# A change to a kernel

A Trainium2 kernel in raw Bass. Each change is traced through the code before it is run; then its result is given, and at the end why.

## The inputs

From the reference program:

~~~python
D_MODEL = 1024
BATCH = 1
SEQ = 256
DEPTH = 1
CHUNK = 64
D_POOL = D_MODEL // 2
POOL_WINDOWS = (2, 4, 8, 16)
POOL_GROUPS = len(POOL_WINDOWS)
POOL_GROUP_DIM = D_POOL // POOL_GROUPS
D_CONV = D_MODEL // 2
CONV_WIDTH = 3
D_IN = D_POOL + 3 * D_CONV + 2 * D_MODEL
N_KEYS = 128
N_EXPERTS = N_KEYS * N_KEYS
PEER_HEADS = 8
PEER_QUERY_DIM = 256
PEER_HALF = PEER_QUERY_DIM // 2
PEER_TOPK = 16
PEER_TOKEN_BLOCK = 128
RMS_EPS = 1e-6
A_HEADS = 8
A_HEAD_DIM = 128
IDX_HEADS = 8
IDX_DIM = 64
TOPK_MAX = 256
Q_BLOCK = 128
REL_BUCKETS = 32
REL_MAX_DIST = 128
B_HEADS = 8
B_HEAD_DIM = D_MODEL // B_HEADS
B_CHUNK = 64
C_HEADS = 4
C_QK_DIM = 256
C_V_DIM = 512
C_CHUNK = 128
N_GROUPS = 4
EXPERTS_PER_GROUP = 8
N_EXPERTS_2 = N_GROUPS * EXPERTS_PER_GROUP
EXPERT_TOPK = 2
D_EXPERT = 512
EPS = 1e-6
A_WIDTH = A_HEADS * A_HEAD_DIM
B_WIDTH = B_HEADS * B_HEAD_DIM
C_QK_WIDTH = C_HEADS * C_QK_DIM
C_V_WIDTH = C_HEADS * C_V_DIM
N_IN = sum(IN_SPLITS)
_drawn_inputs = setup_inputs
def setup_inputs(seed=0):
    out = dict(first_inputs(seed))
    for name, value in second_inputs(seed + 1).items():
        if name != "x":
            out[name + "_2"] = value
    return out
def setup_inputs(seed=0):
    import zlib
    import numpy as np
    out = dict(_drawn_inputs(seed))
    spreads = {}
    factors = {'pool_scale': 2.871,
     'rel_bias_2': 2.79,
     'norm2_g_2': 3.129,
     'hgrn_norm_g_2': 8.0,
     'router_group_b_2': 8.0,
     'router_expert_b_2': 8.0}
    for name, (base, spread) in spreads.items():
        noise = np.random.default_rng([zlib.crc32(name.encode()), seed]).standard_normal(out[name].shape)
        drawn = base * np.exp(spread * noise) if base else spread * noise
        out[name] = jnp.asarray(drawn.astype(out[name].dtype))
    for name, factor in factors.items():
        out[name] = (out[name] * factor).astype(out[name].dtype)
    return out
~~~

## The kernel

This version passes the check below. Parts that the changes do not touch are left out, as marked.

~~~python
from contextlib import ExitStack
import numpy as np
import concourse.bass as bass
from concourse import mybir
F32 = mybir.dt.float32
F32R = mybir.dt.float32r
U32 = mybir.dt.uint32
I32 = mybir.dt.int32
ALU = mybir.AluOpType
ACT = mybir.ActivationFunctionType
AX = mybir.AxisListType
P = 128
RING = 6
HALF = 2048
PARTS = 4
# ... lines 16 to 24 left out
class Queue:
# ... lines 26 to 28 left out
    def wait(self, *tokens):
        for t in tokens:
# ... lines 31 to 36 left out
            if self.met.get(sem.name, 0) < value:
                self.met[sem.name] = value
                self.ops.append(lambda e, s=sem, v=value: e.wait_ge(s, v))
    def last(self):
        return (self.sem, self.count) if self.count else None
    def do(self, fn, *tokens):
        if self.linked:
            self.wait(self.last())
        self.wait(*tokens)
        self.count += 1
        self.ops.append(lambda e: fn(e).then_inc(self.sem, 1))
        return (self.sem, self.count)
    def plain(self, fn, *tokens):
        self.wait(*tokens)
        self.ops.append(fn)
    def dma(self, group, fn, *tokens):
        self.wait(*tokens)
        group.count += 16
        self.ops.append(lambda e: fn(e).then_inc(group.sem, 16))
# ... lines 56 to 59 left out
class Chunk:
    def __init__(self, n, src, sems):
        self.n, self.src, self.slot = n, src, n % RING
        self.tok = (sems[n % RING], 16 * (n // RING + 1))
        self.done = None
class Bank:
    def __init__(self, ap):
        self.ap, self.free = ap, None
class Part:
    def __init__(self, chunk, view, eng):
        self.chunk, self.view, self.eng = chunk, view, eng
class Splitter:
    def __init__(self, T, A, chunk, bufs):
        self.T, self.A, self.chunk, self.bufs = T, A, chunk, bufs
        self.free = [None] * len(bufs)
        self.parts, self.taken, self.made = [], 0, 0
    def expect(self, srcs, engines, cut):
        for src in srcs:
            c = self.chunk(src)
            c.done = []
# ... lines 80 to 85 stand in the diff
    def ahead(self, n):
        while self.made < min(n, len(self.parts)):
            self.split(self.made)
            self.made += 1
    def take(self):
        n = self.taken
        self.taken += 1
        self.ahead(n + PARTS)
        return self.parts[n]
    def split(self, n):
# ... lines 96 to 102 stand in the diff
                         self.free[i])
        p.chunk.done += [a, p.tok]
    def give(self, p, token):
        self.free[self.parts.index(p) % PARTS] = token
def free_dims(ap, *dims):
    return bass.AP(tensor=ap.tensor, offset=ap.offset, ap=[list(ap.ap[0])] + [list(d) for d in dims])
def build(nc, a, out):
    ctx = ExitStack()
    with ctx:
# ... lines 112 to 117 left out
        grow = [sb(f"g{i}", 1024) for i in range(4)]
        cid = sb("cid", 144)
        st = sb("st", 64)
        banks = [Bank(ctx.enter_context(nc.psum_tensor(f"ps{i}", [P, 512], F32))[:, :]) for i in range(8)]
        mod_d = nc.dram_tensor("mod_scratch", [6, 1024], F32, kind="Internal").ap()
        rr_d = nc.dram_tensor("rr_scratch", [8, 512], F32, kind="Internal").ap()
        ring_sems = [sem(f"s_ring{i}") for i in range(RING)]
        V = Queue(sem("s_dve"), True)
        A = Queue(sem("s_act"), True)
        G = Queue(sem("s_pool"), True)
        T = Queue(sem("s_pe"), False)
# ... lines 129 to 131 left out
        def chunk(src):
            c = Chunk(len(chunks), src, ring_sems)
            chunks.append(c)
            c.ap = ring[c.slot][:, :]
            return c
        def halves(src):
            return [src[:, 0:HALF], src[:, HALF:2 * HALF]]
        def pair(src, n):
            return [src[2 * n], src[2 * n + 1]]
        usable = list(range(8))
        turn = [0]
        def bank():
            b = banks[usable[turn[0] % len(usable)]]
            turn[0] += 1
            return b
        scopes = [ExitStack()]
        names = [0]
        def ar(n, dt=F32):
            names[0] += 1
            return scopes[-1].enter_context(nc.sbuf_tensor(f"t{names[0]}", [P, n], dt))[:, :]
        def inner():
            scopes.append(ExitStack())
        def leave():
            scopes.pop().close()
        def barrier():
            toks = [q.last() for q in (T, A, V, G)]
            for q in (T, A, V, G):
                q.wait(*toks)
            return toks
        def split_bufs():
            return [(ar(1024, F32R), ar(1024, F32R)) for _ in range(PARTS)]
        def r3(ap, n):
            return ap.rearrange("p (a b) -> p a b", a=n)
        def mm(o, l, r, start, stop):
            return lambda e: e.matmul(o, l, r, start=start, stop=stop)
# ... lines 167 to 174 left out
        t_x0 = row_load(A, g_x, 0, a["g_mix"][0, :])
# ... lines 176 to 178 left out
        pgw = ar(512)
        invc = ar(1024)
        pcs = ar(4)
# ... lines 182 to 192 left out
        def rmsnorm(src, g, dst, junk, cols, *toks, tiles=(0, 1)):
            first, end = tiles[0], tiles[-1] + 1
            ss, (ms, sq, r, t) = st[:, 0:2], (st[:, 2 * i + first:2 * i + end] for i in range(1, 5))
            for tt in tiles:
                s = A.do(lambda e, tt=tt: e.activation(junk, src[:, tt, :], ACT.Square,
                                                       accum_out=ss[:, tt:tt + 1]), *toks)
            m = V.do(lambda e: e.tensor_scalar(ms, ss[:, first:end], 1.0 / cols, 1e-6, ALU.mult, ALU.add), s)
            s = A.do(lambda e: e.activation(sq, ms, ACT.Sqrt), m)
            inv_sqrt(r, sq, ms, t, s)
            for tt in tiles:
                k = V.do(lambda e, tt=tt: e.scalar_tensor_tensor(
                    out=dst[:, tt, :], in0=src[:, tt, :], scalar=st[:, 6 + tt:7 + tt], in1=g,
                    op0=ALU.mult, op1=ALU.mult), *toks)
            return k
# ... lines 207 to 216 left out
        def transposes(src, dst, nk, *toks):
            got = []
# ... lines 219 to 233 left out
        def transposes_split(src, hi, lo, nk, *toks):
            got = []
            for kp in range(nk // 2):
                b = bank()
                for kk in range(2):
                    for tt in range(2):
                        o = b.ap[:, kk * 256 + tt * 128:kk * 256 + tt * 128 + 128]
                        i = src[:, tt, (2 * kp + kk) * 128:(2 * kp + kk + 1) * 128]
                        f = (lambda e, o=o, i=i: e.transpose(o, i, ident))
                        if kk and tt:
                            t = T.do(f, *toks)
                        else:
                            T.plain(f, b.free, *toks)
                h, l, ps = hi[:, 2 * kp:2 * kp + 2, :], lo[:, 2 * kp:2 * kp + 2, :], r3(b.ap, 2)
                k = A.do(lambda e, h=h, ps=ps: e.activation(h, ps, ACT.Copy), t)
                b.free = V.do(lambda e, h=h, l=l, ps=ps: e.tensor_tensor(l, ps, h.bitcast(F32), ALU.subtract), k)
                got.append(b.free)
            return got[-1]
        def proj_t(sp, rhs, evac, *toks):
            xh, xl = rhs
            for half in range(2):
                b = bank()
                for j in range(2):
                    p = sp.take()
                    o = b.ap[:, j * 256:j * 256 + 256]
                    for k in range(8):
                        T.plain(mm(o, p.lo[:, k, :], xh[:, k, :], k == 0, False), p.tok, b.free, *toks)
                    for k in range(8):
                        T.plain(mm(o, p.hi[:, k, :], xl[:, k, :], False, False))
                    for k in range(8):
                        f = mm(o, p.hi[:, k, :], xh[:, k, :], False, k == 7)
# ... lines 265 to 268 left out
                    sp.give(p, t)
                    if j == 1:
                        b.free = evac(half, b.ap, t)
                    yield
        def proj_n(sp, lhs, evac, *toks):
            xh, xl = lhs
            bs = [bank(), bank()]
            for q in range(4):
                p = sp.take()
                ts = []
                for tt in range(2):
                    rows = slice(tt * 128, tt * 128 + 128)
                    for kk in range(2):
                        k, w = 2 * q + kk, slice(kk * 512, kk * 512 + 512)
                        T.plain(mm(bs[tt].ap, xh[:, k, rows], p.hi[:, w], k == 0, False), p.tok, bs[tt].free, *toks)
                        T.plain(mm(bs[tt].ap, xl[:, k, rows], p.hi[:, w], False, False))
                        f = mm(bs[tt].ap, xh[:, k, rows], p.lo[:, w], False, k == 7)
                        if kk == 1:
                            ts.append(T.do(f))
                        else:
                            T.plain(f)
                sp.give(p, ts[1])
                if q == 3:
                    for tt in range(2):
                        bs[tt].free = evac(tt, bs[tt].ap, ts[tt])
                yield
        def go(gen, beside=lambda: None):
            for _ in gen:
                beside()
        hT = (r3(ar(2048, F32R), 8), r3(ar(2048, F32R), 8))
        hN_f = ar(2048)
        hN = r3(hN_f, 2)
# ... lines 301 to 307 stand in the diff
        sp = Splitter(T, A, chunk, split_bufs())
        msum = [ar(512) for _ in range(2)]
        modr = [ar(512) for _ in range(2)]
        c_ada = []
        def ada_chunks(n):
            return [chunk(src) for src in halves(a["ada_w_2"][n])]
        c_ada = []
# ... lines 315 to 330 stand in the diff
        t_om = [None, None]
        def modulation(first, c_ada, msum, modr, adab, *toks):
            t_am = [None, None]
            ended = []
            def summed(n, i):
                b = bank()
                T.plain(mm(b.ap[0:1, :], one, msum[i], True, False), c_ada[n - first][1].done, b.free, t_ones)
                t_am[i] = T.do(mm(b.ap[0:1, :], ident[0:12, n:n + 1], adab[0:12, :], False, True), *toks)
                return b
            def stored(n, i, b):
                b.free = A.do(lambda e: e.activation(modr[i][0:1, :], b.ap[0:1, :], ACT.Copy), t_am[i], t_om[i])
                t_om[i] = A.dma(g_md[i], lambda e: e.dma_start(
                    mod_d[n // 2:n // 2 + 1, n % 2 * 512:n % 2 * 512 + 512], modr[i][0:1, :]), b.free)
            for n, cs_ in enumerate(c_ada, first):
                i = n % 2
                for k in range(8):
                    c = cs_[k // 4]
                    w = r3(c.ap, 4)[:, k % 4, :]
                    if k == 0:
                        V.do(lambda e, i=i, w=w: e.tensor_scalar(msum[i], w, csg[:, 0:1], None, ALU.mult),
                             c.tok, t_cs, t_am[i], *toks)
                    else:
                        c.done = V.do(lambda e, i=i, w=w, k=k: e.scalar_tensor_tensor(
                            out=msum[i], in0=w, scalar=csg[:, k:k + 1], in1=msum[i], op0=ALU.mult, op1=ALU.add), c.tok)
                    if n > first and k == 3:
                        ended.append(summed(n - 1, 1 - i))
                    if n > first and k == 6:
# ... lines 358 to 365 left out
        def pour(n=2):
            for _ in range(n):
                next(ada, None)
        pre = {}
        for name, dst, off in (("p", pp[0], 16), ("c", cu, 2), ("b", zb, 0), ("v", zv, 0)):
            def evac(half, ps, t, dst=dst, off=off, name=name):
                k = copy_out(1, dst[:, 2 * half:2 * half + 2, off:off + 256], r3(ps, 2), t)
                pre.setdefault(name, []).append(k)
                return k
            go(proj_t(sp, hT, evac, ht), pour)
        for lv in range(4):
            d = 1 << lv
            lo = 2 * d - 1
            V.do(lambda e, lv=lv, d=d, lo=lo: e.tensor_tensor(
                pp[lv + 1][:, :, lo:272], pp[lv][:, lv > 0:, lo:272], pp[lv][:, lv > 0:, lo - d:272 - d], ALU.add),
                pre["p"], z1)
# ... lines 382 to 403 stand in the diff
            for k in (1, 2):
# ... lines 405 to 411 stand in the diff
            def make():
                for n in range(2):
                    def evac(half, ps, t, n=n):
                        k = A.do(lambda e: e.activation(dst[:, 4 * n + 2 * half:4 * n + 2 * half + 2, :], r3(ps, 2),
                                                        ACT.Sigmoid), t, free)
                        got.append(k)
# ... lines 418 to 452 stand in the diff
            for n in range(2):
                b = bank()
                for k in range(8):
                    c = c_wo[n][k // 4]
                    f = mm(b.ap, mT[:, k, tt * 128:tt * 128 + 128], r3(c.ap, 4)[:, k % 4, :], k == 0, k == 7)
                    T.wait(c.tok, b.free, t_m)
                    if k % 4 == 3:
                        c.done = t = T.do(f)
                    else:
                        T.plain(f)
                xs = x[:, tt, n * 512:n * 512 + 512]
                b.free = V.do(lambda e, b=b, xs=xs: e.tensor_tensor(xs, xs, b.ap, ALU.add), t)
            t_h2 = rmsnorm(x, grow[1][:, :], r3(hold, 2), pf_f, 1024, V.last(), tiles=(tt,))
# ... lines 466 to 470 left out
        hN = r3(hold, 2)
# ... lines 472 to 475 left out
        S = S_f.rearrange("p (t h k) -> p t h k", t=2, h=16)
# ... lines 477 to 487 left out
        ab = [ar(256) for _ in range(2)]
# ... lines 489 to 492 left out
        hT = (r3(ar(2048, F32R), 8), r3(ar(2048, F32R), 8))
        rb, ohb, rrs = ar(8), ar(512), ar(512)
        sp = Splitter(T, A, chunk, split_bufs())
        sk_f = ar(2048)
        for n in range(4):
            sp.expect(pair(a["w_q"], n), [G], "cols")
# ... lines 499 to 504 left out
        ht = transposes_split(hN, hT[0], hT[1], 8, t_h2)
# ... lines 506 to 510 left out
        def picks(tt, q):
            o, first = tt * 256 + 64 * q, tt * 128 + 32 * q
            fr = slice(first, first + 32)
# ... lines 514 to 549 left out
        def softmax(tt, q):
            first = tt * 128 + 32 * q
# ... lines 552 to 595 left out
        b.free = t_bt = A.do(lambda e, b=b: e.activation(rrs[0:8, :], b.ap[0:8, :], ACT.Copy), t)
# ... lines 597 to 624 left out
        got = {}
# ... lines 626 to 641 left out
        def add_picks(tt):
            for n in range(2):
                xs, b = x[:, tt, n * 512:n * 512 + 512], sums[tt][n]
                b.free = V.do(lambda e, b=b, xs=xs: e.tensor_tensor(xs, xs, b.ap, ALU.add), t_sum[tt])
        sums = [[bank(), bank()] for _ in range(2)]
        free = {bk: bk.free for bks in sums for bk in bks}
# ... lines 648 to 654 left out
        for c0 in range(0, 256, 2):
# ... lines 656 to 663 left out
            k = V.do(lambda e, c0=c0: e.tensor_tensor(wts[:, c0:c0 + 2], wts[:, c0:c0 + 2], act[:, c0:c0 + 2], ALU.mult),
                     got["act", c0])
            for col in range(c0, c0 + 2):
                s, i, tt = got[col][0], col % 4, col // 128
                d = A.do(lambda e, i=i, col=col: e.activation(diag[i], ident, ACT.Copy, scale=wts[:, col:col + 1]),
# ... lines 669 to 672 left out
            if c0 % 128 == 126:
                t_sum[c0 // 128] = T.last()
# ... lines 675 to 683 left out
        hT = (r3(ar(2048, F32R), 8), r3(ar(2048, F32R), 8))
        mT = r3(ar(2048), 8)
        sg = r3(hold, 8)
        rel = ar(512)
        tmp = r3(rel, 2)
        sp = Splitter(T, A, chunk, split_bufs())
        def run_t(dst, n, toks_out, fn=ACT.Copy):
            def evac(half, ps, t):
                d = dst[:, 4 * n + 2 * half:4 * n + 2 * half + 2, :]
                k = A.do(lambda e: e.activation(d, r3(ps, 2), fn), t)
                toks_out.append(k)
                return k
            return proj_t(sp, hT, evac, ht)
        def run_n(dst, n, toks_out):
            def evac(tt, ps, t):
                d = dst[:, tt, n * 512:n * 512 + 512]
                k = A.do(lambda e: e.activation(d, ps, ACT.Copy), t)
                toks_out.append(k)
                return k
            return proj_n(sp, hT, evac, ht)
        def run_silu(dst, toks_out, free, fix=None):
            def evac(tt, ps, t):
                d = dst[tt]
                k = A.do(lambda e: e.activation(d, ps, ACT.Sigmoid), t, free)
                k = V.do(lambda e: e.tensor_tensor(d, d, ps, ALU.mult), k)
                k2 = V.do(lambda e: e.tensor_tensor(r3(d, 4), r3(d, 4), fix, ALU.mult)) if fix is not None else k
                toks_out.append(k2)
                return k
            return proj_n(sp, hT, evac, ht)
        def wire(names):
            raw = {}
            for name in names:
                kind, src = name[0], name[1]
                if kind == "t":
# ... lines 718 to 723 stand in the diff
        GV, GG = [G, V], [G]
        wa, wb, wc = a["w_branch_a_2"], a["w_branch_b_2"], a["w_branch_c_2"]
        def t_(eng, *ns):
            return [("t", pair(w2, n), eng) for n in ns]
        def n_(eng, *ns):
            return [("n", pair(w2, n), eng) for n in ns]
        raw = wire(t_([V], 4) + t_(GG, 0, 1, 2, 3) + n_(GG, 5, 6) + t_(GG, 27) + t_(GV, 28)
                   + [("raw", [wa[n] for n in range(4)], "a")]
# ... lines 732 to 750 stand in the diff
        aq, ak = r3(aq_f, 8), r3(ak_f, 8)
        iq = r3(ar(1024), 4)
        ikE, ikO = ar(256), ar(256)
        iw = r3(ar(16), 2)
        bias = [r3(ar(8 * 128), 8), r3(ar(8 * 256), 8)]
        Ls = [ar(8 * 128), ar(8 * 256)]
        sc = [ar(128), ar(256)]
        sc2 = [ar(128), ar(256)]
# ... lines 759 to 767 left out
        ht = transposes_split(r3(hold, 2), hT[0], hT[1], 8, t_hold)
        z1 = G.do(lambda e: e.memset(ikE, 0.0))
        z2 = G.do(lambda e: e.memset(ikO, 0.0))
        g_rev = group("rev")
        t_aq, t_av, t_iq, t_oa = [], [], [], []
# ... lines 773 to 779 left out
        k = A.do(lambda e: e.activation(wsh, wsm, ACT.Copy), t_ga)
        t_ws = V.do(lambda e: e.tensor_tensor(wsl, wsm, wsh.bitcast(F32), ALU.subtract), k)
        go(run_t(aq, 0, t_aq))
        w3h, w3l = r3(wsh, 8), r3(wsl, 8)
        b = bank()
        for k in range(8):
            o = b.ap[:, 0:256]
            T.plain(mm(o, w3h[:, k, 0:128], hT[0][:, k, :], k == 0, False), t_ws, b.free)
            T.plain(mm(o, w3h[:, k, 0:128], hT[1][:, k, :], False, False))
            f = mm(o, w3l[:, k, 0:128], hT[0][:, k, :], False, k == 7)
# ... lines 790 to 793 left out
        A.do(lambda e, b=b: e.activation(ikE[0:64, :], b.ap[0:64, 0:256], ACT.Copy), t, z1)
        b.free = t_ik = A.do(lambda e, b=b: e.activation(ikO[64:128, :], b.ap[64:128, 0:256], ACT.Copy), t, z2)
        b = bank()
        iwT = sc2[1][0:8, :]
        for k in range(8):
            o = b.ap[0:8, 0:256]
            T.plain(mm(o, w3h[:, k, 128:136], hT[0][:, k, :], k == 0, False), b.free)
            T.plain(mm(o, w3h[:, k, 128:136], hT[1][:, k, :], False, False))
            f = mm(o, w3l[:, k, 128:136], hT[0][:, k, :], False, k == 7)
# ... lines 803 to 806 left out
        b.free = t = A.do(lambda e, b=b: e.activation(iwT, b.ap[0:8, 0:256], ACT.Copy, scale=IDX_SCALE), t)
        b = bank()
        T.plain(mm(b.ap[:, 0:8], iwT[:, 0:128], ident[0:8, 0:8], True, True), b.free, t)
        t = T.do(mm(b.ap[:, 8:16], iwT[:, 128:256], ident[0:8, 0:8], True, True))
        b.free = t_iw = V.do(lambda e, b=b: e.tensor_copy(iw, r3(b.ap[:, 0:16], 2)), t)
# ... lines 812 to 851 left out
        for tt in range(2):
            hs = 4 >> tt
            for hq in range(8 // hs):
                b = bank()
                bs = bias[tt][:, hq * hs:hq * hs + hs, :]
# ... lines 857 to 863 left out
        for tt in range(2):
            n = 128 * (tt + 1)
            qs = slice(tt * 128, tt * 128 + 128)
            L3 = r3(Ls[tt], 8)
            for hp in range(4):
                b = bank()
# ... lines 870 to 883 left out
            t_L = V.do(lambda e, L3=L3, n=n, tt=tt: e.tensor_tensor(
                L3, L3, free_dims(mx[:, 24 * tt:24 * tt + 8], [1, 8], [0, n]), ALU.subtract))
        t_lg = T.last()
        t_sm = {}
        t_sg, make_a = gates(sp, sg, None, ht)
# ... lines 889 to 899 left out
        oaT = r3(ak_f, 8)
        for tt in range(2):
            L3 = r3(Ls[tt], 8)
            t_pt = []
            for s in range(tt + 1):
                for hq in range(2):
                    b = bank()
# ... lines 907 to 914 left out
                    t_pt.append(b.free)
            for hq in range(2):
                b = bank()
                for j in range(4):
                    h = 4 * hq + j
                    for s in range(tt + 1):
                        f = mm(b.ap[:, j * 128:j * 128 + 128], av[:, s, h * 128:h * 128 + 128], PT[tt][s][:, h, :],
                               s == 0, s == tt)
                        if j == 3 and s == tt:
                            t = T.do(f)
                        else:
# ... lines 926 to 932 stand in the diff
        bq, bk, bb, E, Gt = (ar(2048) for _ in range(5))
        bl = Gt
        bi, bg = r3(ar(2048), 2), r3(ar(2048), 2)
        acc = ar(2048)
        accx = E[:, 0:1024]
        masks = ar(8 * 128).bitcast(I32)
        lbt = ar(40)
# ... lines 940 to 949 left out
        G.do(lambda e, E=E: e.memset(E, 1.0))
        t_rm = G.do(lambda e, E=E: e.memset(free_dims(E, [64, 32]), 0.0))
        t_az = G.do(lambda e, acc=acc: e.memset(acc, 0.0))
        V.do(lambda e: e.tensor_tensor(lbt[:, 8:16], lbt[:, 0:8], lbt[:, 0:8], ALU.subtract), t_gb)
        k = A.do(lambda e: e.activation(lbt[:, 16:24], lbt[:, 8:16], ACT.Exp), V.last())
        V.do(lambda e: e.reciprocal(lbt[:, 24:32], lbt[:, 16:24]), k)
        V.do(lambda e: e.tensor_tensor(lbt[:, 24:32], lbt[:, 24:32], lbt[:, 16:24], ALU.mult))
        V.do(lambda e: e.tensor_tensor(lbt[:, 24:32], lbt[:, 24:32], lbt[:, 24:32], ALU.subtract))
# ... lines 958 to 961 left out
        V.do(lambda e, bk=bk: e.tensor_tensor(b3(bk), b3(bk), om_b, ALU.mult), t_bf)
        V.do(lambda e, bk=bk: e.tensor_tensor(b3(bk), b3(bk), lb_b, ALU.add))
        t_f = V.do(lambda e, bl=bl, bk=bk: e.tensor_scalar(bl, bk, 2.0 ** -63, None, ALU.max))
        V.do(lambda e, bk=bk: e.tensor_scalar(bk, bk, -1.0, 1.0, ALU.mult, ALU.add))
# ... lines 966 to 968 left out
        t_b = V.do(lambda e, bb=bb, E=E, bl=bl: e.tensor_tensor_scan(bb, E, bl, 0.0, ALU.mult, ALU.add), k, t_rm)
        go(run_t(b3(bq), 1, t_bq))
        G3, acc3 = b3(Gt), r3(acc, 16)
        t_sg, make_b = gates(sp, sg, t_m, ht)
# ... lines 973 to 979 left out
        def fill(n):
            for _ in range(n):
# ... lines 982 to 986 left out
        def products(hf, lhs, rhs, *toks):
            bs = []
            for q in range(2 * hf, 2 * hf + 2):
                b = bank()
                for j in range(4):
                    h, half = (4 * q + j) // 2, j % 2
# ... lines 993 to 1043 left out
        V.do(lambda e: e.tensor_tensor(E4[:, :, 0, :], free_dims(bls[:, 0:8], [1, 8], [0, 64]), B4[:, :, 0, :], ALU.subtract), A.last())
        V.do(lambda e: e.tensor_tensor(E4[:, :, 1, :], v8(lastc(1)), B4[:, :, 1, :], ALU.subtract))
# ... lines 1046 to 1050 left out
        V.do(lambda e, E=E, Gt=Gt, bk=bk: e.tensor_tensor(hv(Gt, 0), hv(E, 0), hv(bk, 0), ALU.mult), k, t_mm)
# ... lines 1052 to 1054 left out
        for q in range(2):
            b = bank()
# ... lines 1057 to 1064 left out
            t_ax.append(b.free)
        oN = r3(bq, 2)
        sqj = bk
        t_fin = [T.last(), V.last()]
        bg_f = bg.rearrange("p a b -> p (a b)")
        k = A.do(lambda e, Gt=Gt: e.activation(Gt, bg_f, ACT.Sigmoid), t_fin, t_bg)
        V.do(lambda e, Gt=Gt: e.tensor_tensor(bg_f, bg_f, Gt, ALU.mult), k)
        V.do(lambda e: e.tensor_tensor(r3(bg_f, 16), r3(bg_f, 16), free_dims(hg, [0, 16], [1, 128]), ALU.mult), t_gb)
        t_on = []
        for tt in range(2):
            for q in range(2):
                b = bank()
                for j in range(4):
                    h = 4 * q + j
                    o = b.ap[:, j * 128:j * 128 + 128]
                    v = slice(h * 128, h * 128 + 128)
# ... lines 1081 to 1088 left out
                t_on.append(b.free)
        V.do(lambda e, sqj=sqj, bq=bq: e.tensor_tensor(sqj, bq, bq, ALU.mult), t_on)
        h_ss, h_ms, h_sq, h_r, h_t = (sst[:, 16 * i:16 * i + 16] for i in range(5))
        V.do(lambda e, sqj=sqj: e.tensor_reduce(h_ss, r3(sqj, 16), AX.X, ALU.add))
        t_e = V.do(lambda e: e.tensor_scalar(h_ms, h_ss, 1.0 / 128, 1e-6, ALU.mult, ALU.add))
        for _ in filler:
            pass
        k = A.do(lambda e: e.activation(h_sq, h_ms, ACT.Sqrt), t_e)
        inv_sqrt(h_r, h_sq, h_ms, h_t, k)
        V.do(lambda e, bq=bq: e.tensor_tensor(r3(bq, 16), r3(bq, 16), free_dims(h_r, [1, 16], [0, 128]), ALU.mult))
# ... lines 1099 to 1105 stand in the diff
        cq, ck_ = ar(2048), ar(2048)
        ocT = r3(ar(16 * 256), 16)
        rt1, rt2 = ar(1024), ar(1024)
        at0, at1 = r3(ar(1024), 4), r3(ar(512), 4)
        cv = [r3(ar(1024), 2) for _ in range(2)]
        cg = [r3(ar(1024), 2) for _ in range(2)]
        oc = [r3(rt1, 2), r3(rt2, 2)]
        tab = ar(1536)
# ... lines 1114 to 1122 left out
        for src in (cq, ck_):
# ... lines 1124 to 1131 left out
            V.do(lambda e, s0=s0: e.tensor_tensor(s0, u0, s0, ALU.subtract))
            V.do(lambda e, s1=s1: e.tensor_tensor(s1, s1, cosb, ALU.mult))
            t_rot.append(V.do(lambda e, s1=s1: e.tensor_tensor(s1, s1, u1, ALU.add)))
# ... lines 1135 to 1137 left out
        t_oc = []
        turned = None
        t_cv, t_cg = {}, {}
        def values(h):
            i = h % 2
            t_cv[h], t_cg[h] = [], []
            def evac_v(tt, ps, t):
                k = A.do(lambda e, o=cv[i][:, tt, :]: e.activation(o, ps, ACT.Copy), t, cv_free[i])
                t_cv[h].append(k)
                return k
            go(proj_n(sp, hT, evac_v))
            go(run_silu([cg[i][:, tt, :] for tt in range(2)], t_cg[h], cg_free[i]))
        values(0)
        for h in range(4):
            b = bank()
# ... lines 1153 to 1164 left out
            t_at.append(b.free)
        for h in range(4):
# ... lines 1167 to 1169 left out
            bs = []
            for tt in range(2):
                b = bank()
# ... lines 1173 to 1177 left out
                k = A.do(lambda e, b=b, tt=tt: e.activation(sjunk, b.ap[:, :], ACT.Square,
                                                            accum_out=cst_[:, tt:tt + 1]), t, V.last())
                bs.append(b)
            cv_free[i] = t
            ms, sq, r_, t_ = (cst_[:, 8 * q:8 * q + 2] for q in range(1, 5))
            k = V.do(lambda e, ms=ms: e.tensor_scalar(ms, cst_[:, 0:2], 1.0 / 512, 1e-6, ALU.mult, ALU.add), k)
            k = A.do(lambda e, ms=ms, sq=sq: e.activation(sq, ms, ACT.Sqrt), k)
            inv_sqrt(r_, sq, ms, t_, k)
            for tt in range(2):
                bs[tt].free = k = V.do(lambda e, tt=tt, i=i, b=bs[tt], r_=r_: e.scalar_tensor_tensor(
                    out=oc[i][:, tt, :], in0=b.ap[:, :], scalar=r_[:, tt:tt + 1], in1=cg[i][:, tt, :],
                    op0=ALU.mult, op1=ALU.mult), oc_free[i], t_cg[h])
            cg_free[i] = k
            t_oc += transposes(oc[i], ocT[:, 4 * h:4 * h + 4, :], 4, k)
# ... lines 1192 to 1198 stand in the diff
                b = bank()
                for k in range(8):
                    c = raw["o"][2 * n + k // 4]
                    f = mm(b.ap, mT[:, k, tt * 128:tt * 128 + 128], r3(c.ap, 4)[:, k % 4, :], k == 0, k == 7)
                    T.wait(c.tok, b.free, t_m)
                    if k % 4 == 3:
                        c.done = t = T.do(f)
                    else:
                        T.plain(f)
                xs = x[:, tt, n * 512:n * 512 + 512]
                b.free = V.do(lambda e, b=b, n=n: e.tensor_tensor(
                    rel, b.ap, grow[0][:, n * 512:n * 512 + 512], ALU.mult), t, t_gt1)
                V.do(lambda e, xs=xs: e.tensor_tensor(xs, xs, rel, ALU.add))
            rmsnorm(x, grow[1][:, :], hN, rt1, 1024, V.last(), tiles=(tt,))
            t_hn = V.do(lambda e, tt=tt: e.tensor_tensor(hN[:, tt, :], hN[:, tt, :], grow[2][:, :], ALU.add), t_sh)
        t_g2 = row_load(A, g_r[0], 0, mod_d[5, :], V.last())
        leave()
        toks = barrier()
        leave()
        inner()
        hT = r3(ar(2048), 8)
# ... lines 1220 to 1233 left out
        sgb = [ar(512) for _ in range(2)]
        hge = [ar(512) for _ in range(2)]
        hgT = [(r3(ar(512, F32R), 4), r3(ar(512, F32R), 4)) for _ in range(2)]
        bufs = split_bufs()
        yg = [ar(1024) for _ in range(2)]
# ... lines 1239 to 1245 left out
        ht = transposes(hN, hT, 8, t_hn)
        def weights(T, A, chunk, engines, at_first):
            sp = Splitter(T, A, chunk, bufs)
            for src, ex in ([("eg", 0), ("eu", 0)] + [(src, ex + (src != "ed")) for ex in range(32)
                                                      for src in ("eg", "eu", "ed") if ex + (src != "ed") < 32]):
                sp.expect(halves(a[src][ex]), engines if sp.parts else at_first, "rows")
            sp.ahead(PARTS)
            return sp
        sp = weights(T, A, chunk, [V], [G])
        b = bank()
# ... lines 1256 to 1264 left out
        b.free = V.do(lambda e, b=b: e.tensor_tensor(lg3, r3(b.ap[:, 0:72], 2), free_dims(rbb, [0, 2], [1, 36]), ALU.add), t, t_go)
# ... lines 1266 to 1287 left out
        V.do(lambda e, b=b: e.tensor_scalar(pos[:, 0:8], b.ap[:, 0:8], 1.0, None, ALU.add), t)
        V.do(lambda e: e.tensor_tensor(pos[:, 0:8], pos[:, 0:8], sc4[:, 16:24], ALU.mult))
        V.do(lambda e: e.tensor_scalar(pos[:, 0:8], pos[:, 0:8], -1.0, None, ALU.add))
        b.free = V.do(lambda e, b=b: e.tensor_reduce(cnt[:, 0:1], b.ap[:, 8:12], AX.X, ALU.max))
# ... lines 1292 to 1330 left out
        def experts(T, V, A, sp, first):
            done = {}
# ... lines 1333 to 1377 left out
            def up(ex, between):
                g = ex // 8
                hb, sb_ = hge[ex % 2], sgb[ex % 2]
                got = []
# ... lines 1382 to 1416 left out
                b.free = done["hT", ex] = V.do(lambda e, b=b: e.tensor_tensor(
                    hl, r3(b.ap, 4), hh.bitcast(F32), ALU.subtract), k, done.get(("d", ex - 2)))
# ... lines 1419 to 1442 left out
            def back(g):
                for tt in range(2):
                    for n in range(2):
# ... lines 1446 to 1449 left out
                        xs = x[:, tt, n * 512:n * 512 + 512]
# ... lines 1451 to 1465 left out
        for p in range(1, 256 // CAP):
# ... lines 1467 to 1470 left out
            sems2 = [sem(f"s_ring{i}_{p}") for i in range(RING)]
# ... lines 1472 to 1483 left out
            for q in (T2, V2, A2):
                q.wait(T2.last(), V2.last(), A2.last())
# ... lines 1486 to 1504 left out
        def load(e, cs, before):
            for c in cs:
                if c.n >= RING:
                    done = cs[c.n - RING].done
# ... lines 1509 to 1513 left out
                e.dma_start(c.ap, c.src).then_inc(c.tok[0], 16)
        @block.sync
        def _(e):
# ... lines 1517 to 1522 left out
        def _(e):
            run(e, T.ops)
        @block.vector
        def _(e):
            run(e, V.ops)
        @block.scalar
        def _(e):
            run(e, A.ops)
        @block.gpsimd
        def _(e):
            run(e, G.ops)
def constants():
# ... lines 1535 to 1540 left out
    c[:, C_COS:C_COS + 256] = np.cos(ang)
    c[:, C_SIN:C_SIN + 256] = np.sin(ang)
    s, t = np.arange(128)[:, None], np.arange(256)[None, :]
    for h in range(4):
        g = np.log(1.0 - 2.0 ** (-5.0 - h))
        d = np.where(t >= s, np.exp((t - s) * g), 0.0) * (256.0 ** -0.5)
        c[:, C_DEC + h * 256:C_DEC + h * 256 + 256] = d
    for g, w in enumerate((2, 4, 8, 16)):
        c[:, C_INV + g * 256:C_INV + g * 256 + 256] = 1.0 / np.minimum(np.arange(256) + 1, w)
    rel = np.maximum(255 - np.arange(512), 0)
    relf = np.maximum(rel, 1).astype(np.float32)
    large = 16 + (np.log(relf / np.float32(16)) / np.float32(np.log(8.0)) * np.float32(16)).astype(np.int32)
    bucket = np.where(rel < 16, rel, np.minimum(large, 31))
    c[bucket, C_OH + np.arange(512)] = 1.0
    c[:, C_OH + 512:C_OH + 640] = np.eye(128)[::-1]
    c[:, C_MOE:C_MOE + 128] = np.arange(128)
    c[:, C_MOE + 128:C_MOE + 256] = np.triu(np.ones((128, 128)), 1)
    c[:, C_MOE + 256:C_MOE + 384] = 1.0
    m = np.zeros((P, 8, 128), np.int32)
    s, t = np.arange(128)[:, None], np.arange(128)[None, :]
# ... lines 1561 to 1564 left out
    return c, m.reshape(P, 1024)
def kernel(**inputs):
    import concourse.bacc as bacc
    from concourse.bass_utils import run_bass_kernel_spmd
    i = {k: np.asarray(v) for k, v in inputs.items()}
    def cols(w, cw=512):
        k, n = w.shape
        return w.reshape(k // 128, 128, n // cw, cw).transpose(2, 1, 0, 3).reshape(n // cw, 128, -1)
    def rows(w):
        k, n = w.shape
        return w.reshape(k // 128, 128, n).transpose(1, 0, 2).reshape(128, -1)
    w2 = i["w_in_2"][0]
    offs = np.cumsum([0, 1024, 1024, 1024, 512, 64, 8] + [1024] * 4 + [1024, 1024, 2048, 2048] + [1024] * 3)
    aq, ak, av, iq, ik, iw, bq, bf, bi, bg, cq, ck, cv, cg, ga, gb, gc = (
        w2[:, offs[n]:offs[n + 1]] for n in range(17))
    pairs = lambda w: w.reshape(1024, 4, 128, 2).transpose(0, 1, 3, 2).reshape(1024, 1024)
    big = np.concatenate([aq, ak, iq, av, bq, bf, bi, bg, pairs(cq), pairs(ck), cv, cg, ga, gb, gc], axis=1)
    big = np.concatenate([
        cols(big[:, n * 512:n * 512 + 512], 256) if n not in (5, 6, 11, 12, 13, 14, *range(19, 27))
        else rows(big[:, n * 512:n * 512 + 512]).reshape(128, 2, 2048).transpose(1, 0, 2) for n in range(33)])
    wc = i["w_branch_c_2"][0]
    cst, masks = constants()
    arrays = {
        "x": i["x"], "cst": cst, "masks": masks,
        "g_mix": i["g_mix"], "g_ffn": i["g_ffn"], "g_final": i["g_final"],
        "w_in": cols(i["w_in"][0], 256),
        "pgw": i["pool_group_w"][0].transpose(1, 0, 2).reshape(128, 512),
        "pcs": i["pool_scale"][0].reshape(4, 128).T,
        "cvw": i["conv_w"][0].reshape(3, 4, 128).transpose(2, 0, 1).reshape(128, 12),
        "wbp": cols(i["w_branch_pool"][0]), "wbc": cols(i["w_branch_conv"][0]),
        "w_out": cols(i["w_out"][0]), "w_q": cols(i["w_q"][0], 256),
        "skT": i["sub_keys"][0].transpose(3, 0, 1, 2).reshape(128, 2048),
        "expert_uv": np.concatenate([i["expert_u"][0], i["expert_v"][0]], axis=1),
        "c_2": i["c_2"].reshape(8, 128).T, "ada_w_2": cols(i["ada_w_2"][0]), "ada_b_2": i["ada_b_2"],
        "norm1_g_2": i["norm1_g_2"], "norm2_g_2": i["norm2_g_2"], "final_norm_g_2": i["final_norm_g_2"],
        "w_in_2": big, "w_small": rows(np.concatenate([ik, ik, iw], axis=1)),
# ... lines 1601 to 1607 stand in the diff
        "eg": i["expert_w_gate_2"][0].reshape(32, 8, 128, 512).transpose(0, 2, 1, 3).reshape(32, 128, 4096),
        "eu": i["expert_w_up_2"][0].reshape(32, 8, 128, 512).transpose(0, 2, 1, 3).reshape(32, 128, 4096),
        "ed": i["expert_w_down_2"][0].reshape(32, 4, 128, 1024).transpose(0, 2, 1, 3).reshape(32, 128, 4096),
    }
    nc = bacc.Bacc("TRN2", target_bir_lowering=False, num_devices=1)
    feed, aps = {}, {}
    for name, v in arrays.items():
        feed["in_" + name] = np.ascontiguousarray(v)
        aps[name] = nc.dram_tensor("in_" + name, v.shape, mybir.dt.from_np(v.dtype), kind="ExternalInput").ap()
    out = nc.dram_tensor("out_0", (1, 256, 1024), F32, kind="ExternalOutput").ap()
# ... lines 1618 to 1620 left out
~~~

## The check

Each version is built for the chip and then run in the instruction-level simulator with its race detector on. The run must end, and the outputs must be finite and agree with the reference within bounds. A version can fail by a data race, a semaphore race, a deadlock, NaN or inf, wrong values, a read of memory that it has not written, or a refusal by the build. The simulator fills memory that was never written with NaN and refuses most reads of bytes that still belong to an earlier tile.

## Change 1, to the kernel above

~~~diff
--- before.py
+++ after.py
@@ -80,6 +80,8 @@
             for q in range(2):
                 if cut == "cols":
                     v = c.ap.rearrange("p (k n) -> p k n", k=8)[:, :, q * 128:q * 128 + 128]
+                elif cut == "wide":
+                    v = c.ap.rearrange("p (k n) -> p k n", k=4)[:, :, q * 256:q * 256 + 256]
                 else:
                     v = c.ap[:, q * 1024:q * 1024 + 1024]
                 self.parts.append(Part(c, v, engines[len(self.parts) % len(engines)]))
@@ -96,7 +98,7 @@
         p, i = self.parts[n], n % PARTS
         hi, lo = self.bufs[i]
         if p.view.ndim == 3:
-            hi, lo = (t.rearrange("p (k n) -> p k n", k=8) for t in (hi, lo))
+            hi, lo = (t.rearrange("p (k n) -> p k n", k=p.view.shape[1]) for t in (hi, lo))
         p.hi, p.lo = hi, lo
         a = self.A.do(lambda e: e.activation(hi, p.view, ACT.Copy), p.chunk.tok, self.free[i])
         p.tok = p.eng.do(lambda e: e.tensor_tensor(lo, p.view, hi.bitcast(F32), ALU.subtract), a, p.chunk.tok,
@@ -301,7 +303,8 @@
         pf_f = ar(1024)
         pp = [r3(ar(n * 272), n) for n in (4, 4, 3, 2, 1)]
         cu = r3(ar(4 * 258), 4)
-        zb, zv, aT, bT = (r3(ar(1024), 4) for _ in range(4))
+        zb, zv = (r3(ar(1024), 4) for _ in range(2))
+        abT = tuple(r3(ar(1024, F32R), 4) for _ in range(2))
         pf, cy = r3(pf_f, 4), zv
         mT = r3(ar(2048), 8)
         tmp = r3(ar(512), 2)
@@ -315,16 +318,18 @@
         for n in range(6):
             sp.expect(pair(a["w_in"], n), [G, V], "cols")
             c_ada.append(ada_chunks(n))
-        c_wbp = [chunk(a["wbp"][n]) for n in range(2)]
+        sp.expect(pair(a["wbp"], 0), [G, V], "wide")
         for n in range(6, 8):
             sp.expect(pair(a["w_in"], n), [G, V], "cols")
             c_ada.append(ada_chunks(n))
-        c_wbc = [chunk(a["wbc"][n]) for n in range(2)]
+        sp.expect(pair(a["wbc"], 0), [G, V], "wide")
         c_wo = [[chunk(src) for src in halves(a["w_out"][n])] for n in range(2)]
         t_ones = G.do(lambda e: e.memset(one, 1.0))
         z1 = G.do(lambda e: e.memset(pp[0][:, :, 0:16], 0.0))
         z2 = G.do(lambda e: e.memset(cu[:, :, 0:2], 0.0))
-        ht = transposes_split(hN, hT[0], hT[1], 8, rmsnorm(x, grow[0][:, :], hN, pf_f, 1024, t_x0))
+        k = rmsnorm(x, grow[0][:, :], hN, pf_f, 1024, t_x0)
+        sp.ahead(PARTS)
+        ht = transposes_split(hN, hT[0], hT[1], 8, k)
         k = A.do(lambda e: e.activation(csg, cs, ACT.Sigmoid), c_tok)
         t_cs = V.do(lambda e: e.tensor_tensor(csg, csg, cs, ALU.mult), k)
         g_md = [group(f"mod{i}") for i in range(2)]
@@ -382,22 +387,6 @@
             V.do(lambda e, lv=lv: e.tensor_tensor(pf[:, lv, :], pp[lv + 1][:, 0, 16:272],
                                                   invc[:, lv * 256:lv * 256 + 256], ALU.mult))
         t_pf = V.do(lambda e: e.tensor_tensor(pf, pf, pp[0][:, :, 16:272], ALU.subtract))
-        t_a = []
-        for half in range(2):
-            b = bank()
-            for j in range(2):
-                g = 2 * half + j
-                f = mm(b.ap[:, j * 256:j * 256 + 256], pgw[:, g * 128:g * 128 + 128], pf[:, g, :], True, True)
-                if j:
-                    t = T.do(f)
-                else:
-                    T.plain(f, t_pf, b.free)
-            for j in range(2):
-                g = 2 * half + j
-                k = A.do(lambda e, g=g, j=j, b=b: e.activation(aT[:, g, :], b.ap[:, j * 256:j * 256 + 256],
-                                                               ACT.Copy, scale=pcs[:, g:g + 1]), t)
-            b.free = k
-            t_a.append(k)
         V.do(lambda e: e.tensor_tensor(cu[:, :, 2:258], cu[:, :, 2:258], zv, ALU.mult), pre["c"], pre["v"], z2)
         for g in range(4):
             V.do(lambda e, g=g: e.tensor_scalar(cy[:, g, :], cu[:, g, 0:256], cvw[:, g:g + 1], None, ALU.mult))
@@ -405,7 +394,7 @@
                 V.do(lambda e, g=g, k=k: e.scalar_tensor_tensor(
                     out=cy[:, g, :], in0=cu[:, g, k:k + 256], scalar=cvw[:, 4 * k + g:4 * k + g + 1],
                     in1=cy[:, g, :], op0=ALU.mult, op1=ALU.add))
-        t_b = V.do(lambda e: e.tensor_tensor(bT, cy, zb, ALU.mult), pre["b"])
+        t_b = V.do(lambda e: e.tensor_tensor(cy, cy, zb, ALU.mult), pre["b"])
         sg = r3(hN_f, 8)
         def gates(sp, dst, free, *toks):
             got = []
@@ -418,35 +407,60 @@
                         return k
                     yield from proj_t(sp, hT, evac, *toks)
             return got, make()
-        def branch(c, tmp, kts, blks, sgs, tsg, m0, first, *toks):
-            m_ = mT[:, m0:m0 + 2, :]
-            b = bank()
-            for j, blk in enumerate(blks):
-                for n, (l, r) in enumerate(kts(blk)):
-                    f = mm(b.ap[:, j * 256:j * 256 + 256], l, r, n == 0, n == len(kts(blk)) - 1)
-                    if j == 1 and n == len(kts(blk)) - 1:
+        def pooled():
+            got = []
+            for half in range(2):
+                b = bank()
+                for j in range(2):
+                    g = 2 * half + j
+                    f = mm(b.ap[:, j * 256:j * 256 + 256], pgw[:, g * 128:g * 128 + 128], pf[:, g, :], True, True)
+                    if j:
                         t = T.do(f)
                     else:
-                        T.plain(f, c, b.free, *toks)
+                        T.plain(f, t_pf, b.free)
+                for j in range(2):
+                    g = 2 * half + j
+                    ps, sc = b.ap[:, j * 256:j * 256 + 256], pcs[:, g:g + 1]
+                    k = A.do(lambda e, g=g, ps=ps, sc=sc: e.activation(abT[0][:, g, :], ps, ACT.Copy, scale=sc), t)
+                    b.free = V.do(lambda e, g=g, ps=ps, sc=sc: e.scalar_tensor_tensor(
+                        out=abT[1][:, g, :], in0=ps, scalar=sc, in1=abT[0][:, g, :].bitcast(F32),
+                        op0=ALU.mult, op1=ALU.subtract), k)
+                    got.append(b.free)
+            return got
+        def conved(*toks):
+            k = A.do(lambda e: e.activation(abT[0], cy, ACT.Copy), *toks)
+            return [V.do(lambda e: e.tensor_tensor(abT[1], cy, abT[0].bitcast(F32), ALU.subtract), k)]
+        def block_pair(p, b, xs, first, last, *toks):
+            xh, xl = xs
+            terms = [(p.lo, xh), (p.hi, xl), (p.hi, xh)]
+            for j in range(2):
+                o, cs_ = b.ap[:, j * 256:j * 256 + 256], slice(j * 128, j * 128 + 128)
+                for i, (w, y) in enumerate(terms):
+                    for k in range(4):
+                        f = mm(o, w[:, k, cs_], y[:, k, :], first and i == 0 and k == 0, last and i == 2 and k == 3)
+                        if j == 1 and i == 2 and k == 3:
+                            t = T.do(f)
+                        else:
+                            T.plain(f, p.tok, b.free if first else None, *toks)
+            return t
+        def gated(b, t, m0, sgs, tsg, first):
+            m_, add = mT[:, m0:m0 + 2, :], tmp
             if first:
-                k = V.do(lambda e: e.tensor_tensor(m_, sgs, r3(b.ap[:, :], 2), ALU.mult), t, tsg)
-                b.free = k
+                b.free = k = V.do(lambda e: e.tensor_tensor(m_, sgs, r3(b.ap, 2), ALU.mult), t, tsg)
             else:
-                b.free = V.do(lambda e: e.tensor_tensor(tmp, sgs, r3(b.ap[:, :], 2), ALU.mult), t, tsg)
-                k = V.do(lambda e: e.tensor_tensor(m_, m_, tmp, ALU.add))
-            return t, k
+                b.free = V.do(lambda e: e.tensor_tensor(add, sgs, r3(b.ap, 2), ALU.mult), t, tsg)
+                k = V.do(lambda e: e.tensor_tensor(m_, m_, add, ALU.add))
+            return k
         t_m = None
-        for br, (c, rhs, toks) in enumerate(((c_wbp, aT, t_a), (c_wbc, bT, t_b))):
+        for br in range(2):
             t_sg, make = gates(sp, sg, t_m)
             go(make, pour)
+            toks = conved(T.last(), t_b) if br else pooled()
             for q in range(4):
-                w = r3(c[q // 2].ap, 4)
-                t, t_m = branch(c[q // 2].tok, tmp,
-                                lambda blk, w=w, rhs=rhs: [(w[:, k, blk * 128:blk * 128 + 128], rhs[:, k, :])
-                                                           for k in range(4)],
-                                (q % 2 * 2, q % 2 * 2 + 1), sg[:, 2 * q:2 * q + 2, :], t_sg[q],
-                                2 * q, br == 0, toks)
-                c[q // 2].done = t
+                b, p = bank(), sp.take()
+                t = block_pair(p, b, abT, True, True, toks)
+                sp.give(p, t)
+                t_m = gated(b, t, 2 * q, sg[:, 2 * q:2 * q + 2, :], t_sg[q], br == 0)
                 if br:
                     pour(1)
         for tt in range(2):
@@ -718,6 +732,8 @@
                     sp.expect(src, name[2], "cols")
                 elif kind == "n":
                     sp.expect(src, name[2], "rows")
+                elif kind == "w":
+                    sp.expect(src, name[2], "wide")
                 else:
                     raw.setdefault(name[2], []).extend(chunk(v) for v in src)
             return raw
@@ -732,19 +748,20 @@
                    + t_(GV, 9, 10, 7, 8) + n_(GV, 11, 12) + n_(GG, 13, 14) + t_(GG, 29, 30)
                    + [("raw", [wb[n] for n in range(4)], "b")]
                    + t_(GV, 15, 16, 17, 18) + n_(GV, 19, 23, 20, 24, 21, 25, 22, 26) + t_(GV, 31, 32)
-                   + [("raw", [wc[n] for n in range(8)], "c")]
+                   + [("w", pair(wc, n), GV) for n in range(4)]
                    + [("raw", halves(a["w_out_2"][n]), "o") for n in range(2)])
-        def merge(cks, oT, nk, first, toks, t_sg):
-            for u in range(4):
-                cs_ = cks[u * (nk // 8):(u + 1) * (nk // 8)]
-                ws_ = [r3(c.ap, 8) for c in cs_]
-                t, k = branch([c.tok for c in cs_], tmp,
-                              lambda blk: [(ws_[kk // 8][:, kk % 8, blk * 128:blk * 128 + 128], oT[:, kk, :])
-                                           for kk in range(nk)],
-                              (0, 1), sg[:, 2 * u:2 * u + 2, :], t_sg[u], 2 * u, first, toks)
-                for c in cs_:
-                    c.done = t
-            return k
+        def merge(cks, oT, first, toks, t_sg):
+            for u, c in enumerate(cks):
+                b, w = bank(), r3(c.ap, 8)
+                for j in range(2):
+                    for k in range(8):
+                        f = mm(b.ap[:, j * 256:j * 256 + 256], w[:, k, j * 128:j * 128 + 128], oT[:, k, :], k == 0, k == 7)
+                        if j == 1 and k == 7:
+                            c.done = t = T.do(f)
+                        else:
+                            T.plain(f, c.tok, b.free, *toks)
+                t = gated(b, t, 2 * u, sg[:, 2 * u:2 * u + 2, :], t_sg[u], first)
+            return t
         inner()
         toks = [T.last(), A.last(), V.last(), G.last()]
         aq_f, ak_f = ar(2048), ar(2048)
@@ -926,7 +943,7 @@
                             T.plain(f, b.free, t_pt, t_av)
                 b.free = copy_out(hq, oaT[:, 4 * hq:4 * hq + 4, tt * 128:tt * 128 + 128], r3(b.ap[:, :], 4), t, t_lg)
                 t_oa.append(b.free)
-        t_m = merge(raw["a"], oaT, 8, True, t_oa, t_sg)
+        t_m = merge(raw["a"], oaT, True, t_oa, t_sg)
         toks = barrier()
         leave()
         inner()
@@ -1099,7 +1116,7 @@
         k = V.do(lambda e, oN=oN, bg=bg: e.tensor_tensor(oN, oN, bg, ALU.mult), t_bg)
         obT = b3(bb)
         t_ob = transposes(oN, obT, 8, k)
-        t_m = merge(raw["b"], obT, 8, False, t_ob, t_sg)
+        t_m = merge(raw["b"], obT, False, t_ob, t_sg)
         toks = barrier()
         leave()
         inner()
@@ -1192,7 +1209,26 @@
             oc_free[i] = T.last()
         t_sg, make_c = gates(sp, sg, t_m, ht)
         go(make_c)
-        t_m = merge(raw["c"], ocT, 16, False, t_oc, t_sg)
+        bs = [bank() for _ in range(4)]
+        t_hT = [T.last()] * 2
+        t_sp = {}
+        def parted(kq):
+            i, v = kq % 2, ocT[:, 4 * kq:4 * kq + 4, :]
+            hi, lo = (t[:, 4 * i:4 * i + 4, :] for t in hT)
+            k = A.do(lambda e: e.activation(hi, v, ACT.Copy), t_oc, t_hT[i])
+            t_sp[kq] = V.do(lambda e: e.tensor_tensor(lo, v, hi.bitcast(F32), ALU.subtract), k)
+            return hi, lo
+        xs = [parted(0), parted(1)]
+        for kq in range(4):
+            for q in range(4):
+                p = sp.take()
+                t = block_pair(p, bs[q], xs[kq % 2], kq == 0, kq == 3, t_sp[kq])
+                sp.give(p, t)
+                if kq == 3:
+                    t_m = gated(bs[q], t, 2 * q, sg[:, 2 * q:2 * q + 2, :], t_sg[q], False)
+            t_hT[kq % 2] = t
+            if kq < 2:
+                xs[kq] = parted(kq + 2)
         hN = r3(hold, 2)
         for tt in range(2):
             for n in range(2):
@@ -1601,7 +1637,7 @@
         "rel_bias_2": i["rel_bias_2"],
         "hgrn_lb_raw_2": i["hgrn_lb_raw_2"].reshape(8, 128).T, "hgrn_norm_g_2": i["hgrn_norm_g_2"],
         "w_branch_a_2": cols(i["w_branch_a_2"][0], 256), "w_branch_b_2": cols(i["w_branch_b_2"][0], 256),
-        "w_branch_c_2": np.stack([cols(wc[0:1024], 256), cols(wc[1024:2048], 256)], axis=1).reshape(8, 128, 2048),
+        "w_branch_c_2": np.concatenate([cols(wc[n * 512:n * 512 + 512]) for n in range(4)]),
         "w_out_2": cols(i["w_out_2"][0]),
         "rw": rows(np.concatenate([i["router_group_w_2"][0], i["router_expert_w_2"][0]], axis=1)),
         "rb": np.concatenate([i["router_group_b_2"], i["router_expert_b_2"]], axis=1),
~~~

### Trace

1. Hunks in order.
 - `expect`: new cut "wide", a view [128,4,256] of a 2048-column chunk.
 - `split`: the hi/lo rearrange takes k from `p.view.shape[1]`.
 - Buffers: aT and bT (1024 F32 each) become `abT`, two 1024 F32R.
 - wbp and wbc chunks go through the Splitter as wide parts; `sp.ahead(PARTS)` comes before the transposes.
 - The pool-group matmuls move into `pooled()`, after the gates.
 - `t_b` is written in place on cy.
 - `branch` becomes `conved`, `block_pair` and `gated`.
 - `wire` gets kind "w"; `merge` handles K=1024 only.
 - Branch c: four banks held over four K quarters, ocT split into halves of hT.
 - Host layout of `w_branch_c_2`.

2. Shapes. wbp is `cols` of a 512x1024 weight, giving (2,128,2048), each row k=4 by n=512. "wide" with q=0,1 takes columns 0..255 and 256..511, shape [128,4,256]. hi and lo of 1024 elements become [128,4,256]. Old "cols" parts have shape[1]=8, as before. Host side: `cols(wc[n*512:...])` is (2,128,2048) for each n, so `pair(wc, n)` covers K rows 512n..512n+511, and part q covers output columns 256q..256q+255. This agrees with `mT[:, 2q:2q+2]`.

3. Part order in the first phase. Expected: w_in 0..5 (parts 0..23), wbp (24..27), w_in 6,7 (28..35), wbc (36..39). Taken: four `proj_t` calls (0..15), gates br 0 (16..23), wbp loop (24..27), gates br 1 (28..35), wbc loop (36..39). They agree.

4. Can the ring stall? Chunks: four per n (two w_in, two ada), so n=5 is 20..23, wbp 24,25, w_in 6 is 26,27, ada 6 is 28,29, w_in 7 is 30,31, ada 7 is 32,33, wbc 34,35, w_out 36..39. Splitting runs three parts ahead.
 - Part 24 is split at take 21 and needs chunk 18 done, ada 4's first half. If a pour is one k (the yield is in a left-out line), that is pour 36, and 42 have been made.
 - Part 32 is split at take 29 (chunk 30). The load order needs chunk 23, ada 5's second half, pour 48, and 50 are made.
 - Part 36 at take 33 needs chunk 28, pour 52, and 58 are made.
 No cycle appears. All other waits name tokens emitted earlier.

5. Does the early `sp.ahead(PARTS)` upset anything? Parts 0..3 use chunks 0,1 and fresh buffers. Their A, G and V work waits only on chunk tokens and on ops queued earlier, and the transposes follow. Nothing there is read before it is written.

6. F32R operands. `abT[0]` is written by an activation with F32R output, `abT[1]` by V with F32R output and the hi half bitcast to F32. `scalar_tensor_tensor` has one PSUM tensor (ps), one SBUF tensor and a [P,1] scalar `sc`, which is legal: at most one tensor input from PSUM. Sizes equal the old aT and bT, so SBUF space does not grow.

7. `conved` overwrites abT after `T.last()`. That token is a matmul of the br 1 gates, later in the queue than all br 0 block matmuls, and the Trainium skill's tensor-engine page says matmuls complete in program order. V's write of `abT[1]` waits on A's k. Closed by `toks = conved(T.last(), t_b)`. pf is reused as rmsnorm junk only after `V.last()`, whose additions wait on later matmuls.

8. `pooled` reads one bank from two engines. For g=0, A reads columns 0..255, then V reads them after k. For g=1, A reads columns 256..511 waiting only on t and on its own g=0 copy, so it can run while V still reads columns 0..255 of the same bank. The Trainium skill's PSUM page says a ScalarE read against a VectorE read of one bank and quadrant collides on hardware, even on disjoint columns. No line orders these two. Both are reads of disjoint columns and no bytes conflict, so whether the race detector reports the pair is not settled by the code. This is a possible B, left open.

9. `block_pair` in the first phase: first=True, last=True. For j=0 twelve matmuls run, the first with start; then j=1 likewise in columns 256..511 of the same bank. The start of j=1 clears the bank's written bits, but the j=0 group has already ended and its data stays. Closed by the order `for j in range(2)` around all terms.

10. `merge` for branches a and b: each j runs k=0..7 to its end before the next j opens, then `gated` reads after t. `toks` is a list unpacked by `*toks`. Fine.

11. Branch c, splitting. `parted(0)` and `parted(1)` write hT blocks 0..3 and 4..7 after `T.last()`, which covers make_c, the last reader of hT. `parted(2)` waits on `t_hT[0] = t`, the last matmul of kq=0; `parted(3)` likewise after kq=1. `ocT[:, 4*kq:4*kq+4]` waits on `t_oc`. Parts 16 in all, taken in kq, q order as queued. No race there.

12. Branch c, accumulation. Does the written-bit state survive from one kq to the next? Start is `first and i == 0 and k == 0`, evaluated for each j, with first = (kq == 0).
 - kq=0, bank bs[0]: j=0 starts, columns 0..255 get bits set and hold head 0's part sum. Its last matmul has stop=False, so the group is open.
 - Then j=1, i=0, k=0 has start=True in columns 256..511 of the same bank. The Trainium skill's PSUM page says such a matmul clears the bits over the whole 2 KiB bank in the quadrants written, here all four, and not only its own columns. The bits of columns 0..255 are now clear while the data remains.
 - kq=1, j=0, first matmul: start=False, bits clear, so it overwrites the partial sum of kq=0; the other eleven accumulate.
 - kq=1, j=1: bits set, so it adds properly.
 - kq=2 and kq=3: no further start, both halves add properly.
 At kq=3 columns 0..255 hold quarters 1..3 only, columns 256..511 all four. The same happens in bs[1], bs[2] and bs[3].

13. Effect. Each `gated(bs[q], ...)` adds to `mT[:, 2q]` a value without the first 512 rows of the contraction, that is, all of head 0. Half of the 1024 output channels lose a quarter of branch c. The values are finite. mT then goes through w_out_2 into x, the second norm, the router and the experts, so the error reaches the output at a size far above rounding.

14. Ranking. By the PSUM page the lost partial sum in step 12 is certain on every schedule, since it follows from program order on one engine. The bank sharing in `pooled` comes earlier but is a pair of reads and may not be reported. The forecast is a run that ends with finite but wrong values; the smaller alternative is a bank conflict reported in `pooled`.

Verdict before the run: it gives wrong values (chance of passing: 8 in 100).

### Result

The version failed with a data race.

~~~text
PsumBankConflict: PSUM bank conflict (core 0): Activation READ(ps5) and the earlier DVE READ(ps5) both use PSUM bank 5, partitions 0-31, and nothing orders them: the earlier instruction is DVE instruction #98 and engine Activation is only synchronized with DVE instructions through #88.
Prior Instruction I-14723 : DVE TensorScalarPtr wait:S[s_act]>=53 out=[dt.float32r@t20_set:[[1024, 128], [1, 256]]] in=[dt.float32@ps5_set:[[512, 128], [1, 256]], dt.float32@t4_set:[[4, 128], [1, 1]], dt.float32@t19_set:[[1024, 128], [1, 256]]] op0=AluOpType.mult reverse0=False op1=AluOpType.subtract reverse1=False apply_transpose=False is_tensor_scalar_addr=False is_scalar_tensor_tensor=True is_tensor_tensor_scan=False negate_second_output=False  update:S[s_dve]++1
Current Instruction I-22320 : ACT Activation wait:S[s_act]>=53 out=[dt.float32r@t19_set+256:[[1024, 128], [1, 256]]] in=[dt.float32@ps5_set+256:[[512, 128], [1, 256]], 0, dt.float32@t4_set+1:[[4, 128], [1, 1]], 0] func=ActivationFunctionType.Copy  update:S[s_act]++1
~~~

## Trying a fix

Step 8 found this fault: Activation's read at `ps5_set+256` follows DVE instruction #98 in ps5, but Activation is synchronized only through #88. Its copy must wait for `b.free`. Step 12's second start per bank is mended too, in `block_pair`.

~~~diff
--- before.py
+++ after.py
@@ -422,5 +422,5 @@
                     g = 2 * half + j
                     ps, sc = b.ap[:, j * 256:j * 256 + 256], pcs[:, g:g + 1]
-                    k = A.do(lambda e, g=g, ps=ps, sc=sc: e.activation(abT[0][:, g, :], ps, ACT.Copy, scale=sc), t)
+                    k = A.do(lambda e, g=g, ps=ps, sc=sc: e.activation(abT[0][:, g, :], ps, ACT.Copy, scale=sc), t, b.free)
                     b.free = V.do(lambda e, g=g, ps=ps, sc=sc: e.scalar_tensor_tensor(
                         out=abT[1][:, g, :], in0=ps, scalar=sc, in1=abT[0][:, g, :].bitcast(F32),
@@ -438,5 +438,5 @@
                 for i, (w, y) in enumerate(terms):
                     for k in range(4):
-                        f = mm(o, w[:, k, cs_], y[:, k, :], first and i == 0 and k == 0, last and i == 2 and k == 3)
+                        f = mm(o, w[:, k, cs_], y[:, k, :], first and j == 0 and i == 0 and k == 0, last and i == 2 and k == 3)
                         if j == 1 and i == 2 and k == 3:
                             t = T.do(f)
~~~

At `j == 1`, `b.free` is the DVE token of `j == 0`, emitted earlier, so the bank reads are ordered without a cycle. With one start per bank, `j == 1` finds its bits clear and overwrites, and later quarters add to both halves. No buffer or part count changes. The risk is a fault further on, in the ring or the branch c buffers, hidden by the early stop; a pass is more likely. Chance of passing: 83 in 100.

The patched version stopped with an error in the simulator.

~~~text
RuntimeError: I-3221: start=False matmul into ps7 outside an open accumulation group in that PSUM bank (none started, already stopped, or the data belongs to another group): missing start=True?
~~~

### A second try, on top of the first

The bank conflict no longer shows; the second mend of the first try fell short. The earlier conflict put `g` 0 of `pooled` in ps5, so `half` 1 takes ps6 and the first `block_pair` ps7. There `first` and `last` are both True: `j == 0` stops its group, and `j == 1` then began with start=False outside any open group, as I-3221 reports. Putting the start back for each `j` cures this call but brings back step 12's loss in branch c, where groups stay open over quarters. A repair must close each group before the next start in its bank. Gating is linear, so every quarter can run closed groups and `gated` can add its product to `mT`. This needs no start=False matmul on cleared columns, unlike one group shared by both halves.

~~~diff
--- before.py
+++ after.py
@@ -438,5 +438,5 @@
                 for i, (w, y) in enumerate(terms):
                     for k in range(4):
-                        f = mm(o, w[:, k, cs_], y[:, k, :], first and j == 0 and i == 0 and k == 0, last and i == 2 and k == 3)
+                        f = mm(o, w[:, k, cs_], y[:, k, :], first and i == 0 and k == 0, last and i == 2 and k == 3)
                         if j == 1 and i == 2 and k == 3:
                             t = T.do(f)
@@ -1223,8 +1223,7 @@
             for q in range(4):
                 p = sp.take()
-                t = block_pair(p, bs[q], xs[kq % 2], kq == 0, kq == 3, t_sp[kq])
+                t = block_pair(p, bs[q], xs[kq % 2], True, True, t_sp[kq])
                 sp.give(p, t)
-                if kq == 3:
-                    t_m = gated(bs[q], t, 2 * q, sg[:, 2 * q:2 * q + 2, :], t_sg[q], False)
+                t_m = gated(bs[q], t, 2 * q, sg[:, 2 * q:2 * q + 2, :], t_sg[q], False)
             t_hT[kq % 2] = t
             if kq < 2:
~~~

Each half now opens and stops before the other starts, as in `proj_t`, and a bank's next quarter waits for the `b.free` that `gated` sets. The sixteen products each add into `mT` in VectorE order, so no partial sum is lost. No new buffer is needed, and each part's split is queued before the product that follows it, so no cycle is expected. Changed rounding and unseen later phases remain as small risks; a pass is likely. Chance of passing: 87 in 100.

The patched version passed the check.

The run confirms both mends together. The wait on `b.free` cures the bank conflict, and closed groups with sixteen `gated` additions avoid step 12's loss, though no run tested either hunk alone or showed that loss; the patched version was not run on a chip. It gives up accumulation in PSUM over quarters and one overlap in `pooled`. Queueing both activations of a half first, with both V ops waiting for the second one's token, would also order the reads.

## Why change 1 failed

The rule is the message's: two engines on one bank and the same partitions need an order, even for reads of disjoint columns. The Trainium skill's PSUM page agrees, per bank and quadrant. In the earlier passing kernel only A read the bank in the pool-group step, with `b.free = k`.

A chip could be harmed too: the skill measures `PSUM_COLLISION` and wrong data for overlapping ScalarE and VectorE reads, and one semaphore value releases both. That overlap was not run on a chip.

The first try's run gives a second rule: for matmuls issued as `mm` does, with start and stop alone, the simulator refuses a start=False matmul when its bank has no open group that it belongs to. By the same page the chip goes by the written bits, and a stop changes none, so it would have overwritten the cleared columns. The original form had a start for each `j`, which is safe only while the other half's group is closed. The old `branch` kept to that.

The trace in hindsight. Step 8 found the exact pair and then left it open: "whether the race detector reports the pair is not settled by the code". It assumed that reads without a byte conflict might go unreported, although the cited page includes read against read. The printed waits (`t` for A, `k` for V) were enough.

Step 14 then ranked it as merely possible. The missing order holds on every schedule, and `pooled()` precedes branch c, so it is met first.

Step 12's fault is a sound reading of the PSUM page: the start of j=1 clears the bits of columns 0..255 while the j=0 group is still open. No run reached it in that form. The ring counts in step 4 recount correctly, on its stated assumption that a pour is one k, since that yield is in a left-out line.

To carry over. When a change makes a second engine access a PSUM bank, check that a wait orders each of its accesses, in one direction or the other, against the first engine's accesses to the same bank and quadrant. This holds even where both only read and the columns are disjoint; in a loop, check the first engine's next access as well.
